# A change to a kernel

A Trainium2 kernel in raw Bass. Each change is traced through the code before it is run; then its result is given, and at the end why.

## The inputs

From the reference program:

~~~python
D_MODEL = 1024
BATCH = 1
SEQ = 1024
DEPTH = 1
DEC_BATCH = 1
DEC_SEQ = 256
PAST_LEN = 128
D_MIX = D_MODEL
HY_WIDTH = D_MIX // 2
HY_STREAMS = 3
SHORT_CONV = 3
FILT_BANDS = 16
FILT_EMB = 1 + 2 * FILT_BANDS
FILT_HIDDEN = 64
DECAY_TARGET = 1e-2
FAST_DECAY_PCT = 0.3
SLOW_DECAY_PCT = 1.5
N_HEADS = 8
QK_NOPE = 64
QK_ROPE = 32
QK_DIM = QK_NOPE + QK_ROPE
V_DIM = 64
MLA_WIDTH = N_HEADS * V_DIM
Q_LORA = 256
KV_LORA = 128
ROPE_THETA = 10000.0
Q_BLOCK = 128
D_FF = 4 * D_MODEL
PLE_DIM = 256
EPS = 1e-6
IN_COLS = HY_STREAMS * HY_WIDTH + Q_LORA + KV_LORA + QK_ROPE
kernel_name = "hymba_hyena_mla_encoder"
F32 = jnp.float32
~~~

## The kernel

This version passes the check below. Parts that the changes do not touch are left out, as marked.

~~~python
import math
from contextlib import ExitStack
import numpy as np
import concourse.bass as bass
from concourse import mybir
F32 = mybir.dt.float32
F32R = mybir.dt.float32r
ALU = mybir.AluOpType
ACT = mybir.ActivationFunctionType
AX = mybir.AxisListType
P = 128
D = 1024
LP, LS = 1024, 256
T = LP + LS
KD = D // P
HW = 512
CT = HW // P
NH, NOPE, ROPE, QK = 8, 64, 32, 96
DFF = 4096
PLE = 256
EPS = 1e-6
BANK = 512
# ... lines 23 to 32 stand in the diff
B_GATE = B_PLE + 2
B_END = B_GATE + 8
J_IN = 0
J_LAT = J_IN + 18
J_K = J_LAT + 3
J_ATT = J_K + 5
J_LT = J_ATT + 24
J_MIX = J_LT + 5
# ... lines 41 to 49 left out
PCOL, _n = {}, 0
for _name, _w in PARAMS:
    PCOL[_name] = _n
    _n += _w
NPARAM = _n
GROUPS = 10
class Steps:
    def __init__(self, eng, sem):
        self.eng, self.sem, self.start, self.count = eng, sem, 0, 0
    def did(self, ins):
        ins.then_inc(self.sem, 1)
        self.count += 1
    def settle(self, but=0):
        self.eng.wait_ge(self.sem, self.start + self.count - but)
    def link(self, ins):
        self.did(ins)
        self.settle()
    def enter(self, i, per):
        self.before, self.per = self.start + self.count, per
        self.start, self.count = i * per + self.before, 0
    def leave(self, times):
        assert self.count == self.per, (self.count, self.per)
        self.start, self.count = self.before + times * self.per, 0
def build(nc, A, OUT):
    with ExitStack() as ctx:
        def sem(name):
            return ctx.enter_context(nc.semaphore(name))
        SLAB = 212448
        ctx.enter_context(nc.sbuf_tensor("slab", [P, SLAB // 4], F32))
        BASE = 16512
        def at(name, cols, offset, dt=F32, parts=P):
            assert offset % 32 == 0 and offset + 4 * cols <= SLAB - 32, (name, offset + 4 * cols)
            return nc.alloc_sbuf_tensor_at(name, [parts, cols], dt, offset=BASE + offset)
        TB, GB = 4 * T, 4 * BANK
        PRM, LSUM, NMAX, CON, RING = 0, 384, 704, 736, 1760
        R1 = RING + 6 * 4096
        R2 = R1 + 16 * TB
        ZB = -(-CT * 4 * TZ // 32) * 32
        R3 = R2 + 2 * ZB
        R4 = R3 + 4 * TB
        prm = at("prm", NPARAM, PRM)
        lsum = at("lsum", 10 * NH, LSUM)
        nmax = at("nmax", 2, NMAX)
        con = at("con", 2 * P, CON)
        root = at("root", 20, R4 + 8 * TB)
        rinv = at("rinv", 20, R4 + 8 * TB + 96)
        gmax = at("gmax", 2, R4 + 8 * TB + 192)
        ones, ident = con[:, 0:P], con[:, P:2 * P]
# ... lines 98 to 119 stand in the diff
        XL = at("XL", KD * T, R1 + KD * TB, F32R)
        xst = at("xst", KD * T, R2)
# ... lines 122 to 131 left out
        Y = at("Y", 20 * BANK, R1)
        zT = at("zT", 10 * BANK, R1 + 20 * GB)
        yh = [at(f"yh{s}", 2 * BANK, R1 + 30 * GB + s * 2 * GB, F32R) for s in range(2)]
# ... lines 135 to 143 stand in the diff
        selq = con2[:, 0:1]
        selk = [con2[:, 8 * k:8 * k + 8] for k in range(1, 6)]
# ... lines 146 to 178 left out
        ps = ctx.enter_context(nc.psum_tensor("ps", [P, 8 * BANK], F32))
# ... lines 180 to 182 left out
        def bank(k, n=BANK):
            return ps[:, k * BANK:k * BANK + n]
        def sub(t, k):
            return t[:, k * P:(k + 1) * P]
        prm_in, filt_in, decay_in = sem("prm_in"), sem("filt_in"), sem("decay_in")
        w_in0, w_in1 = sem("w_in0"), sem("w_in1")
        w_loaded = [w_in0, w_in1]
        w_hi, w_lo = sem("w_hi"), sem("w_lo")
        mm_done, acc_free = sem("mm_done"), sem("acc_free")
        dve_step = sem("dve_step")
# ... lines 193 to 198 stand in the diff
        x_sq, x_sum, x_hi, x_lo, rms = sem("x_sq"), sem("x_sum"), sem("x_hi"), sem("x_lo"), sem("rms")
        z_ready, zt_mm, zt_ev, hy_done = sem("z_ready"), sem("zt_mm"), sem("zt_ev"), sem("hy_done")
        p_ready, p_hi, p_lo, inv_mm, inv_ev = [sem(n) for n in ("p_ready", "p_hi", "p_lo", "inv_mm", "inv_ev")]
        tab_in, con2_in, lat_n, lat_hi, lat_lo = [sem(n) for n in ("tab_in", "con2_in", "lat_n", "lat_hi", "lat_lo")]
        kr_t, kr_u, kr_s = sem("kr_t"), sem("kr_u"), sem("kr_s")
        c_sq, c_rt, c_f, c_hi, c_lo, v_hi = [sem(n) for n in ("c_sq", "c_rt", "c_f", "c_hi", "c_lo", "v_hi")]
        k_sq, k_rt, kinv_ready, headsel_ready = [sem(n) for n in ("k_sq", "k_rt", "kinv_ready", "headsel_ready")]
        diag_ready, lt_out = sem("diag_ready"), sem("lt_out")
        s_mm, s_max, s_exp, t_mm, t_hi, t_lo, pv_mm, o_cp, o_ev = [
            sem(n) for n in ("s_mm", "s_max", "s_exp", "t_mm", "t_hi", "t_lo", "pv_mm", "o_cp", "o_ev")]
        linv_ready, xr_in, pst_in = sem("linv_ready"), sem("xr_in"), sem("pst_in")
        ss_ready = sem("ss_ready")
        n_sq, n_sum, n_rt, n_f, n_hi, n_lo = [sem(n) for n in ("n_sq", "n_sum", "n_rt", "n_f", "n_hi", "n_lo")]
        h_v, h_hi, h_lo = sem("h_v"), sem("h_hi"), sem("h_lo")
        pp_sq, sig_used, y_done, y_out = sem("pp_sq"), sem("sig_used"), sem("y_done"), sem("y_out")
        block = ctx.enter_context(nc.Block())
# ... lines 215 to 217 left out
        def halves(s):
            return [(FIRST[s] + e, 4 * e, 4) for e in range(2)] if QT[s][1] < 8 else [(FIRST[s], 0, 2)]
        @block.sync
        def _(sp):
            def load_block(b, slot):
                sp.dma_start(wst[slot][:, :], A["wb"][bass.ds(b, 1)].rearrange("a p c -> p (a c)")
                             ).then_inc(w_loaded[slot], 16)
# ... lines 225 to 262 stand in the diff
                load_next(i * 2 + (B_ATT + 2), B_ATT % 2)
                load_next(i * 2 + (B_ATT + 3), (B_ATT + 1) % 2)
            load_next(B_OUT + 1, (B_OUT + 1) % 2)
            sp.wait_ge(o_ev, 40)
            sp.dma_start(X[:, :], A["xT"]).then_inc(xr_in, 16)
# ... lines 268 to 270 left out
            sp.wait_ge(h_lo, 32)
            for k in range(2):
                sp.dma_start(pst[k][:, :], tok(A["pT"], k)).then_inc(pst_in, 16)
# ... lines 274 to 278 left out
            with sp.Fori(0, KD) as m:
                sp.wait_ge(y_done, m + 1)
                sp.dma_start(OUT[:, bass.ds(m * T, T)], X[:, bass.ds(m * T, T)]).then_inc(y_out, 16)
            sp.wait_ge(y_out, 16 * KD)
        @block.scalar
        def _(act):
            fn = nc.scalar.activation
            def split(b, free=None, landed=None):
                act.wait_ge(w_loaded[b % 2], 16 * (b // 2 + 1) if landed is None else landed)
                if free is not None:
                    act.wait_ge(*free)
                fn(wh[b % 2][:, :], wst[b % 2][:, :], ACT.Copy).then_inc(w_hi, 1)
            def split_in(i, per, b, free):
                split(b, free, i * (8 * per) + 16 * (b // 2 + 1))
            def roots(job, n, done, cols=10, col=0, slot=None):
# ... lines 294 to 305 stand in the diff
                    act.wait_ge(kst_out[g % 2], 16 * (g // 2))
# ... lines 307 to 329 stand in the diff
            split(B_IN + 4, (mm_done, J_IN + 5))
            for k, t in enumerate([xsq, xss, kvsq]):
# ... lines 332 to 338 stand in the diff
            roots(J_LAT, P, n_rt, col=10)
            for t in range(10):
                act.wait_ge(zt_mm, t + 1)
                fn(zT[:, t * BANK:(t + 1) * BANK], bank(4 + t % 4), ACT.Copy).then_inc(zt_ev, 1)
# ... lines 343 to 373 stand in the diff
            def key_squares(pair):
                act.wait_ge(mm_done, J_K + pair + 1)
                fn(ksq[pair][:, :], acc(J_K + pair), ACT.Square).then_inc(k_sq, 1)
# ... lines 377 to 379 left out
            fn(cshift[64:96, :], crot[96:128, :], ACT.Copy).then_inc(kr_u, 1)
# ... lines 381 to 383 left out
            fn(kroped[96:128, :], kroped[64:96, :], ACT.Copy).then_inc(kr_u, 1)
# ... lines 385 to 395 left out
            with act.Fori(0, 4) as p:
# ... lines 397 to 407 left out
                def exponentials(s):
# ... lines 409 to 413 left out
                    fn(ex[s % 2][:, 0:n], ps[:, s % 2 * 1024:s % 2 * 1024 + n], ACT.Exp,
                       bias=nmax[:, s % 2:s % 2 + 1], scale=rinv[:, h * 10 + t:h * 10 + t + 1],
# ... lines 416 to 516 left out
            for m in range(KD):
# ... lines 518 to 524 left out
                fn(dsq[:, :], acc(j), ACT.Sigmoid).then_inc(acc_free, 1)
                if m == 0:
# ... lines 527 to 532 stand in the diff
            st = Steps(dve, dve_step)
            def split(b, slot):
                dve.wait_ge(w_hi, b + 1)
                V.tensor_tensor(wl[slot][:, :], wst[slot][:, :], wh[slot][:, :].bitcast(F32),
                                ALU.subtract).then_inc(w_lo, 1)
# ... lines 538 to 543 left out
            def tell(s):
                st.settle()
                dve.sem_inc(s, 1)
            def tt(o, a, b, op):
                st.did(V.tensor_tensor(o, a, b, op))
            def axpy(o, c, a, b, op=ALU.add):
                st.did(V.scalar_tensor_tensor(o, a, c, b, ALU.mult, op))
            def scale(o, a, c):
                st.did(V.tensor_scalar(o, a, c, None, ALU.mult))
# ... lines 553 to 582 stand in the diff
                    return tiles(y, {0: 0, 8: 1}[r] if r in (0, 8) else 4 + 2 * (r - 1) + im)
                A, S_, I_ = ALU.add, ALU.subtract, ALU.subtract
# ... lines 585 to 646 left out
                st.settle(but=2)
                tt(Y_(3, 1), t[7], t[5], A)
# ... lines 649 to 661 stand in the diff
            tt(t[1], k_[17], k_[19], ALU.add)
            tt(tiles(yfilt, 18), k_[16], k_[18], ALU.subtract)
            tt(tiles(yfilt, 19), k_[17], k_[19], ALU.subtract)
            st.settle()
            tt(tiles(yfilt, 2), t[0], t[1], ALU.add)
# ... lines 667 to 678 stand in the diff
                                       ALU.mult, ALU.subtract).then_inc(x_lo, 1)
                dve.wait_ge(x_sq, k + 1)
                if k == 0:
                    V.tensor_copy(xss[:, :], xsq[:, :]).then_inc(x_sum, 1)
# ... lines 683 to 703 stand in the diff
                dve.wait_ge(mm_done, J_IN + m + 3)
                if m == 2:
                    V.tensor_tensor(tok(lat, m), acc(J_IN + 2 + m), rx[:, :], ALU.mult).then_inc(lat_n, 1)
# ... lines 707 to 712 left out
            V.tensor_tensor(xsq[:, :], xsq[:, :], xss[:, :], ALU.add).then_inc(ss_ready, 1)
            for s in range(2):
                dve.wait_ge(kst_out[s], 16 * 5)
# ... lines 716 to 723 stand in the diff
                    w0, w1, w2, bias = [prm[:, bass.ds(i * 24 + (PCOL["conv"] + 4 * u + q), 1)] for q in range(4)]
# ... lines 725 to 729 left out
                    st.link(V.tensor_scalar(hc[:, :], hraw[:, 1:1 + TZ], w1, bias, ALU.mult, ALU.add))
                    st.link(V.scalar_tensor_tensor(hc[:, :], hraw[:, 0:TZ], w0, hc[:, :], ALU.mult, ALU.add))
# ... lines 732 to 739 stand in the diff
            dve.sem_inc(acc_free, 1)
            diagonal(kvsq, 10)
            for k in range(3):
                dve.wait_ge(mm_done, J_LAT + (2 if k < 2 else 3))
# ... lines 744 to 752 left out
            st.did(V.tensor_copy(Y[:, 18 * BANK:20 * BANK], zT[:, 8 * BANK:10 * BANK]))
            tell(y_ready)
# ... lines 755 to 799 stand in the diff
            I_ = lambda r: w[5 + 2 * (r - 1)]
# ... lines 801 to 1151 left out
        def _(pe):
            mm = nc.tensor.matmul
            def passes(out, terms, first=True, last=True):
                n = len(terms)
                for k, ((ah, al), (bh, bl)) in enumerate(terms):
                    mm(out, ah, bh, start=first and k == 0, stop=False)
                    mm(out, ah, bl, start=False, stop=False)
                    ins = mm(out, al, bh, start=False, stop=last and k == n - 1)
                return ins
            def weights_ready(b):
                pe.wait_ge(w_lo, b + 1)
# ... lines 1163 to 1165 left out
            def linear(j, jslot, slot, subs, xs, waits=()):
                slot_ready(j)
                for k, (s, (xh, xl)) in enumerate(zip(subs, xs)):
                    if waits:
                        pe.wait_ge(*waits[k])
                    for a, b in ((wh, xh), (wh, xl), (wl, xh)):
                        for o, n in TOKENS:
                            ins = mm(acc(jslot)[:, o:o + n], sub(a[slot], s), b[:, o:o + n],
# ... lines 1174 to 1176 left out
            def sums(j, jslot, squares, col=0, vec=None):
                for t in range(10):
                    ins = mm(acc(jslot)[:, col + t:col + t + 1], sub(squares, t), ones[:, 0:1] if vec is None else vec,
                             start=True, stop=True)
                return ins
            def spread_diagonal(j, n, d):
                slot_ready(j)
                pe.wait_ge(diag_ready, n)
                for o, w in TOKENS:
                    ins = mm(acc(j)[:, o:o + w], ones, d[:, o:o + w], start=True, stop=True)
                ins.then_inc(mm_done, 1)
            pe.wait_ge(filt_in, 64)
            pe.wait_ge(prm_in, 32)
# ... lines 1190 to 1220 stand in the diff
            linear(J_IN, J_IN, B_IN % 2, range(KD), xs, [(x_lo, k + 1) for k in range(KD)])
            pe.wait_ge(x_sum, KD)
# ... lines 1223 to 1237 left out
            sums(J_LAT, J_LAT, kvsq, col=10).then_inc(mm_done, 1)
# ... lines 1239 to 1242 left out
            for t in range(10):
                col = t * P + (t >= 8)
                if t >= 4:
                    pe.wait_ge(zt_ev, t - 3)
                for c in range(CT):
# ... lines 1248 to 1283 stand in the diff
            pe.wait_ge(lat_lo, 1)
            for pair in range(4):
# ... lines 1286 to 1289 left out
            for o, n in TOKENS:
                for k, t in enumerate(ksq + [krsq]):
                    ins = mm(acc(J_K + 4)[0:NH, o:o + n], selk[k], t[:, o:o + n], start=(k == 0), stop=(k == 4))
            ins.then_inc(mm_done, 1)
            pe.wait_ge(lat_lo, 3)
            pe.wait_ge(kr_u, 2)
            with pe.Fori(0, 4) as p:
# ... lines 1297 to 1304 left out
                for h in range(2):
                    slot_ready(jp(2 + h))
                    for o, n in TOKENS:
                        ins = mm(acc(J_ATT + 2 + h)[:, o:o + n], headsel[:, h * P:(h + 1) * P], kinv[:, o:o + n],
# ... lines 1309 to 1312 left out
                for h in range(2):
                    ins = sums(jp(4), J_ATT + 4, csq[h], col=10 * h, vec=selq)
# ... lines 1315 to 1317 left out
                for t in range(10):
                    ins = passes(acc(J_ATT + 5)[:, t * P:(t + 1) * P],
# ... lines 1320 to 1434 left out
def fft_tables():
    out = np.zeros((GROUPS, P, 1024))
    b = np.arange(P)[:, None]
    for g in range(GROUPS):
        n, R = (512, 4) if g in (1, 9) else (2048, 16)
        two = 2.0 / n
        if g >= 2:
            r = 1 if g == 9 else g - 1
            th = 2 * np.pi * b * (R * np.arange(P)[None, :] + r) / n
            c, s = np.cos(th), np.sin(th)
            out[g, :, 0:512] = np.concatenate([c, -s, -s, -c], 1)
            out[g, :, 512:] = two * np.concatenate([c.T, s.T, -s.T, c.T], 1)
        else:
            h = np.arange(64)[None, :]
            t0, t1 = 2 * np.pi * b * R * h / n, 2 * np.pi * b * (R * h + R // 2) / n
            m = [np.zeros((P, P)) for _ in range(4)]
            m[0][:, :64], m[1][:, 64:] = np.cos(t0), np.cos(t1)
            m[2][:, :64], m[3][:, 64:] = -np.sin(t0), -np.sin(t1)
            nyquist = (-1.0) ** b[:, 0]
            m[2][:, 0] = nyquist
            out[g, :, 0:512] = np.concatenate(m, 1)
            i = [np.zeros((P, P)) for _ in range(4)]
            i[0][:64], i[1][64:] = two * np.cos(t0.T), two * np.cos(t1.T)
            i[2][:64], i[3][64:] = -two * np.sin(t0.T), -two * np.sin(t1.T)
            i[0][0] = 1.0 / n
            i[2][0] = nyquist / n
            out[g, :, 512:] = np.concatenate(i, 1)
    return out.astype(np.float32)
def filter_constants():
    feats, decays = [], []
    for L in (LP, LS):
        t = np.linspace(0.0, 1.0, L, dtype=np.float32)[:, None]
        w = np.float32(2.0 * math.pi) * np.arange(L, dtype=np.float32)[:, None] / np.float32(L)
        f = np.linspace(1e-4, 15, 16, dtype=np.float32)[None, :]
        z = np.concatenate([t, np.cos(f * w), -np.sin(f * w)], axis=-1)
        deltas = np.abs(np.linspace(math.log(1e-2) / 0.3, math.log(1e-2) / 1.5, HW, dtype=np.float32))
# ... lines 1471 to 1477 stand in the diff
    pos = np.concatenate([np.arange(LP), np.arange(LS)]).astype(np.float32)
    inv = np.float32(10000.0) ** (-(2.0 * np.arange(16, dtype=np.float32)) / np.float32(ROPE))
# ... lines 1480 to 1484 left out
def selections():
    con = np.concatenate([np.ones((P, P)), np.eye(P)], 1)
# ... lines 1487 to 1493 left out
def subtiles(w):
    k, m = w.shape
# ... lines 1496 to 1505 stand in the diff
    cols = [w_in[:, a:b] for a, b in order] + [np.concatenate([both, both], 1)]
    for c in range(CT):
# ... lines 1508 to 1514 stand in the diff
            q = np.concatenate([q, q[:, 64:][:, SWAP]], 1)
            wb[B_ATT + 1 + 2 * p, 2 * h:2 * h + 2] = subtiles(q)[:, 0]
        kv = w_kv_b[:, 2 * p * P:(2 * p + 2) * P].reshape(P, 2, P)
        wb[B_ATT, p] = kv[:, :, 0:64].reshape(P, P)
# ... lines 1519 to 1526 left out
def parameters(p):
    out = np.zeros((P, NPARAM), np.float32)
    def put(name, cols):
        out[:cols.shape[0], PCOL[name]:PCOL[name] + cols.shape[1]] = cols
    for name, src in (("attn_norm", "attn_norm_w"), ("mlp_norm", "mlp_norm_w"), ("ple_norm", "ple_norm_w"),
                      ("hy_norm", "hy_out_norm_w"), ("mla_norm", "mla_out_norm_w"), ("q_a", "q_a_norm_w"),
                      ("kv_a", "kv_a_norm_w"), ("filt_bias", "filt_bias")):
# ... lines 1534 to 1538 left out
    put("q_norm", np.concatenate([q, q[64:][SWAP]])[:, None])
    put("k_norm", np.concatenate([k[:64], k[:64]])[:, None])
# ... lines 1541 to 1548 stand in the diff
    return np.ascontiguousarray(x.reshape(-1, P, T).transpose(1, 0, 2).reshape(P, -1))
def kernel(**inputs):
# ... lines 1551 to 1553 left out
    one = {k: v[0] for k, v in p.items()}
    feat, decay = filter_constants()
    tabq, tabk = rotary_tables()
    con, con2 = selections()
    arrays = {
        "xT": feature_major(one["x_prompt"], one["x_sample"]),
        "pT": feature_major(one["p_prompt"][0], one["p_sample"][0]),
        "wb": weight_blocks(one["w_in"], one["w_q_b"], one["w_kv_b"], one["w_out"], one["w_mlp1"],
# ... lines 1562 to 1572 stand in the diff
    y = run_bass_kernel_spmd(nc, [arrays], core_ids=[0]).results[0]["yT"]
    y = np.asarray(y).reshape(P, KD, T).transpose(2, 1, 0).reshape(T, D)
    return np.ascontiguousarray(y[:LP])[None], np.ascontiguousarray(y[LP:])[None]
~~~

## The check

Each version is built for the chip and then run in the instruction-level simulator with its race detector on. The run must end, and the outputs must be finite and agree with the reference within bounds. A version can fail by a data race, a semaphore race, a deadlock, NaN or inf, wrong values, a read of memory that it has not written, or a refusal by the build. The simulator fills memory that was never written with NaN and refuses most reads of bytes that still belong to an earlier tile. The race detector takes semaphore waits and drains, with what follows from them, as order. Queue order serves between TensorE's matmuls and transposes, except in the row-tile case below; on another engine it does not order a compute instruction's write after an earlier compute instruction's read, whatever the distance. It also counts as data races, when nothing orders them, two engines on one PSUM bank and 32-partition quadrant, reads included; two matmuls from different row tiles of one tiling mode into one bank and quadrant; and two Pool instructions in which different Q7 cores both read or both write the same 16 partitions, the cores being counted from each operand's start partition. A wait on an engine's compute instruction covers its earlier compute instructions. Most reads of SBUF or PSUM bytes last written under another tensor's name are refused, padding included.

## Change 1, to the kernel above

~~~diff
--- before.py
+++ after.py
@@ -23,10 +23,8 @@
 TOKENS = [(0, 512), (512, 512), (1024, 256)]
 TZ = T + 1
 SEG = [(0, 0, LP), (LP + 1, LP, LS)]
-B_FILT = 0
-B_IN = B_FILT + 5
-B_SPEC = B_IN + 16
-B_ATT = B_SPEC + 10
+B_IN = 0
+B_ATT = B_IN + 16
 B_OUT = B_ATT + 9
 B_MLP = B_OUT + 8
 B_PLE = B_MLP + 64
@@ -98,22 +96,26 @@
         wst = [at(f"wst{s}", 1024, RING + 4096 * s) for s in range(2)]
         wh = [at(f"wh{s}", 1024, RING + 4096 * (2 + s), F32R) for s in range(2)]
         wl = [at(f"wl{s}", 1024, RING + 4096 * (4 + s), F32R) for s in range(2)]
+        tables = [(wh[k // 2][:, k % 2 * BANK:(k % 2 + 1) * BANK], wl[k // 2][:, k % 2 * BANK:(k % 2 + 1) * BANK])
+                  for k in range(4)]
+        stage = [wst[k // 2][:, k % 2 * BANK:(k % 2 + 1) * BANK] for k in range(4)]
         def tok(t, k):
             return t[:, k * T:(k + 1) * T]
         def par(name, k=0):
             return prm[:, PCOL[name] + k:PCOL[name] + k + 1]
-        feat = at("feat", 2560, R1, parts=33)
-        farg = at("farg", 2560, R1 + 10240, parts=64)
-        frnd = at("frnd", 2560, R1 + 20480, parts=64)
-        fhid = at("fhid", 2560, R1 + 30720, parts=64)
+        feat = at("feat", T, R1, parts=66)
+        farg = at("farg", T, R1 + TB)
+        frnd = at("frnd", T, R1 + 2 * TB)
+        fhid = at("fhid", T, R1 + 3 * TB)
         decay = at("decay", 20 * BANK, R1 + 40960)
         kern = at("kern", 20 * BANK, R3)
         kst = [at(f"kst{s}", 2 * BANK, R3 + 40960 + 4096 * s) for s in range(2)]
-        fw1 = at("fw1", 64, R3 + 49152, parts=33)
-        fw2 = at("fw2", 64, R3 + 49408, parts=64)
-        fw3 = at("fw3", 1024, R3 + 49664, parts=64)
+        fw1 = at("fw1", P, R3 + 49152, parts=66)
+        fw2 = at("fw2", P, R3 + 49664)
+        fw3 = at("fw3", 1024, R3 + 50176)
         yfilt = at("yfilt", 20 * BANK, R1)
         ftmp = at("ftmp", 10 * BANK, R1 + 40960)
+        fsum = at("fsum", 8 * BANK, R1 + 61440)
         fyh = [at(f"fyh{s}", 2 * BANK, R1 + 61440 + 4096 * s, F32R) for s in range(2)]
         fyl = [at(f"fyl{s}", 2 * BANK, R1 + 69632 + 4096 * s, F32R) for s in range(2)]
         XH = at("XH", KD * T, R1, F32R)
@@ -135,9 +137,9 @@
         kfr = [at(f"kfr{s}", 2 * BANK, R1 + 34 * GB + s * 2 * GB) for s in range(2)]
         yl = [at(f"yl{s}", 2 * BANK, R4 + s * 2 * GB, F32R) for s in range(2)]
         btmp = at("btmp", 8 * BANK, R4 + 4 * GB)
-        pf = at("pf", 2 * BANK, R4 + 12 * GB)
-        ph = at("ph", 2 * BANK, R4 + 14 * GB, F32R)
-        pl = at("pl", 2 * BANK, R4 + 16 * GB, F32R)
+        pf = [at(f"pf{s}", 2 * BANK, R4 + (12 + 6 * s) * GB) for s in range(2)]
+        ph = [at(f"ph{s}", 2 * BANK, R4 + (14 - 6 * s) * GB, F32R) for s in range(2)]
+        pl = [at(f"pl{s}", 2 * BANK, R4 + (16 - 6 * s) * GB, F32R) for s in range(2)]
         om = x0c
         kroped, krsq, tabq = [at(n, T, R3 + k * TB) for k, n in enumerate(["kroped", "krsq", "tabq"])]
         con2 = at("con2", 560, R3 + 3 * TB)
@@ -193,6 +195,8 @@
         filt_mm, filt_arg, filt_sin, y_ready = sem("filt_mm"), sem("filt_arg"), sem("filt_sin"), sem("y_ready")
         kern_ev = sem("kern_ev")
         y_hi, y_lo, spec_mm, spec_free = sem("y_hi"), sem("y_lo"), sem("spec_mm"), sem("spec_free")
+        table_in = [sem(f"table_in{k}") for k in range(4)]
+        table_hi, table_lo = sem("table_hi"), sem("table_lo")
         kst_out0, kst_out1, kf_in0, kf_in1 = sem("kst_out0"), sem("kst_out1"), sem("kf_in0"), sem("kf_in1")
         kst_out, kf_in = [kst_out0, kst_out1], [kf_in0, kf_in1]
         x_in = [sem(f"x_in{k}") for k in range(KD)]
@@ -225,38 +229,50 @@
             def load_next(b, slot):
                 sp.wait_ge(w_lo, b - 1)
                 load_block(b, slot)
+            def load_forward(g):
+                if g >= 4:
+                    sp.wait_ge(table_lo, g - 3)
+                sp.dma_start(stage[g % 4], A["tab"][g][:, 0:BANK]).then_inc(table_in[g % 4], 16)
             sp.dma_start(feat[:, :], A["feat"]).then_inc(filt_in, 16)
             sp.dma_start(fw1[:, :], A["w1"]).then_inc(filt_in, 16)
             sp.dma_start(prm[:, :], A["prm"]).then_inc(prm_in, 16)
             sp.dma_start(fw2[:, :], A["w2"]).then_inc(filt_in, 16)
+            sp.dma_start(con[:, :], A["con"]).then_inc(prm_in, 16)
             sp.dma_start(fw3[:, :], A["w3"]).then_inc(filt_in, 16)
-            sp.dma_start(con[:, :], A["con"]).then_inc(prm_in, 16)
             sp.dma_start(decay[:, :], A["decay"]).then_inc(decay_in, 16)
-            load_block(0, 0)
-            load_block(1, 1)
+            for g in range(8):
+                load_forward(g)
             for k in range(KD):
                 sp.dma_start(tok(xst, k), tok(A["xT"], k)).then_inc(x_in[k], 16)
-            for b in range(2, 5):
-                load_next(b, b % 2)
             for g in range(GROUPS):
                 sp.wait_ge(spec_free, g + 1)
                 sp.dma_start(A["kf"][g], kst[g % 2][:, :]).then_inc(kst_out[g % 2], 16)
-            load_next(5, 1)
-            with sp.Fori(0, 8) as i:
-                load_next(i * 2 + 6, 0)
-                load_next(i * 2 + 7, 1)
+                if g < 2:
+                    load_forward(g + 8)
+                if g == 7:
+                    sp.wait_ge(table_lo, GROUPS)
+                    load_block(B_IN, 0)
+                    load_block(B_IN + 1, 1)
+            with sp.Fori(0, 7) as i:
+                load_next(i * 2 + (B_IN + 2), B_IN % 2)
+                load_next(i * 2 + (B_IN + 3), (B_IN + 1) % 2)
             for s in range(2):
                 sp.wait_ge(kst_out[s], 16 * 5)
             sp.wait_ge(mm_done, J_LAT)
+            sp.wait_ge(w_lo, 16)
             for g in range(GROUPS):
                 if g >= 2:
-                    sp.wait_ge(p_ready, g - 1)
+                    sp.wait_ge(table_lo, 2 * g + 9)
+                sp.dma_start(wst[g % 2][:, :], A["tab"][g]).then_inc(table_in[g % 2], 16)
+                if g >= 2:
+                    sp.wait_ge(spec_free, GROUPS + g - 1)
                 sp.dma_start(kfr[g % 2][:, :], A["kf"][g]).then_inc(kf_in[g % 2], 16)
-                load_next(g + B_SPEC + 1, g % 2)
+            sp.wait_ge(table_lo, 3 * GROUPS)
+            load_block(B_ATT, B_ATT % 2)
+            load_block(B_ATT + 1, (B_ATT + 1) % 2)
             sp.wait_ge(hy_done, 1)
             sp.dma_start(ctab[:, :], A["tabk"]).then_inc(tab_in, 16)
             sp.dma_start(ctab2[:, :], A["tabq"]).then_inc(tab_in, 16)
-            load_next(B_ATT + 1, (B_ATT + 1) % 2)
             sp.wait_ge(kr_t, 2)
             sp.dma_start(con2[:, :], A["con2"]).then_inc(con2_in, 16)
             with sp.Fori(0, 4) as i:
@@ -294,12 +310,9 @@
                 act.wait_ge(mm_done, job + 1)
                 fn(root[:, col:col + cols], acc(job if slot is None else slot)[:, col:col + cols], ACT.Sqrt,
                    bias=par("eps"), scale=1.0 / n).then_inc(done, 1)
-            act.wait_ge(prm_in, 32)
-            split(0)
             for layer in range(2):
                 act.wait_ge(filt_arg, layer + 1)
                 fn(fhid[:, :], farg[:, :], ACT.Sin).then_inc(filt_sin, 1)
-            split(1)
             def spectrum_out(g):
                 act.wait_ge(spec_mm, g + 1)
                 if g >= 2:
@@ -307,23 +320,21 @@
                 fn(kst[g % 2][:, :], ps[:, g % 2 * 1024:g % 2 * 1024 + 1024], ACT.Copy).then_inc(spec_free, 1)
             act.wait_ge(y_ready, 1)
             for g in range(GROUPS):
-                if g in (2, 4, 6):
-                    split(g // 2 + 1, (spec_mm, g))
                 if g >= 2:
                     act.wait_ge(spec_mm, g - 1)
                 fn(fyh[g % 2][:, :], yfilt[:, g * 1024:(g + 1) * 1024], ACT.Copy).then_inc(y_hi, 1)
                 if g >= 1:
                     spectrum_out(g - 1)
             spectrum_out(GROUPS - 1)
-            split(B_IN, (spec_mm, 8))
             act.wait_ge(spec_mm, GROUPS)
+            split(B_IN)
             for k in range(KD):
                 act.wait_ge(x_in[k], 16)
                 fn(tok(XH, k), tok(xst, k), ACT.Identity, scale=par("attn_norm", k)).then_inc(x_hi, 1)
                 if k >= 1:
                     act.wait_ge(x_sum, k)
                 fn(xsq[:, :], tok(xst, k), ACT.Square).then_inc(x_sq, 1)
-            split(B_IN + 1, (spec_mm, 10))
+            split(B_IN + 1)
             roots(J_IN + 1, D, n_rt)
             split(B_IN + 2, (mm_done, J_IN + 1))
             split(B_IN + 3, (mm_done, J_IN + 3))
@@ -332,7 +343,7 @@
                 act.wait_ge(lat_n, k + 1)
                 fn(t[:, :], tok(lat, k), ACT.Square).then_inc(n_sq, 1)
             split(B_IN + 5, (mm_done, J_IN + 6))
-            with act.Fori(0, 6) as i:
+            with act.Fori(0, 5) as i:
                 split_in(i, 2, B_IN + 6, (mm_done, i * 2 + (J_IN + 7)))
                 split_in(i, 2, B_IN + 7, (mm_done, i * 2 + (J_IN + 8)))
             roots(J_LAT, 256, n_rt)
@@ -343,31 +354,32 @@
             def y_part(g, slot, src):
                 act.wait_ge(spec_mm, g + (GROUPS - 1))
                 fn(yh[slot][:, :], src, ACT.Copy).then_inc(y_hi, 1)
-            def p_part(g):
+            def p_part(g, slot):
                 act.wait_ge(p_ready, g + 1)
-                if not isinstance(g, int) or g >= 1:
-                    act.wait_ge(inv_mm, g)
-                fn(ph[:, :], pf[:, :], ACT.Copy).then_inc(p_hi, 1)
+                if not isinstance(g, int) or g >= 2:
+                    act.wait_ge(inv_mm, g - 1)
+                fn(ph[slot][:, :], pf[slot][:, :], ACT.Copy).then_inc(p_hi, 1)
             def inverse_out(g, slot, dst):
                 act.wait_ge(inv_mm, g + 1)
                 fn(dst.rearrange("p (h c b) -> p h c b", h=2, c=CT),
                    ps[:, (4 + 2 * slot) * BANK:(6 + 2 * slot) * BANK].rearrange(
                        "p (c h b) -> p h c b", c=CT, h=2), ACT.Copy).then_inc(inv_ev, 1)
             act.wait_ge(y_ready, 2)
-            for g in range(2):
-                y_part(g, g, Y[:, g * 1024:(g + 1) * 1024])
-            p_part(0)
-            inverse_out(0, 0, Y[:, 0:1024])
-            with act.Fori(0, 4) as i:
+            for g in range(4):
+                y_part(g, g % 2, Y[:, g * 1024:(g + 1) * 1024])
+                if g >= 2:
+                    p_part(g - 2, g % 2)
+            with act.Fori(0, 3) as i:
                 for u in range(2):
-                    split_in(i, 2, B_SPEC + 2 + u, (inv_mm, i * 2 + (u + 1)))
-                    y_part(i * 2 + (2 + u), u, Y[:, bass.ds(i * 2048 + (2 + u) * 1024, 1024)])
-                    p_part(i * 2 + (1 + u))
-                    inverse_out(i * 2 + (1 + u), 1 - u, Y[:, bass.ds((i * 2 + (1 + u)) * 1024, 1024)])
-            split(B_ATT, (inv_mm, 9))
-            p_part(9)
-            inverse_out(9, 1, Y[:, 9 * 1024:10 * 1024])
-            split(B_ATT + 1, (inv_mm, 10))
+                    y_part(i * 2 + (4 + u), u, Y[:, bass.ds(i * 2048 + (4 + u) * 1024, 1024)])
+                    p_part(i * 2 + (2 + u), u)
+                    inverse_out(i * 2 + u, u, Y[:, bass.ds((i * 2 + u) * 1024, 1024)])
+            for g in range(8, 12):
+                if g < GROUPS:
+                    p_part(g, g % 2)
+                inverse_out(g - 2, g % 2, Y[:, (g - 2) * 1024:(g - 1) * 1024])
+            split(B_ATT)
+            split(B_ATT + 1)
             act.wait_ge(hy_done, 1)
             for k in (2, 0, 1):
                 fn(tok(LH, k), tok(lat, k), ACT.Copy).then_inc(lat_hi, 1)
@@ -527,6 +539,31 @@
                     roots(J_GATE + 1, D, n_rt)
                 if m < 6:
                     split(B_GATE + 2 + m, (mm_done, j + 1))
+        @block.gpsimd
+        def _(pool):
+            G = nc.gpsimd
+            def split(k, src, n):
+                th, tl = tables[k]
+                G.tensor_copy(th, src).then_inc(table_hi, 1)
+                pool.wait_ge(table_hi, n)
+                G.tensor_tensor(tl, src, th.bitcast(F32), ALU.subtract).then_inc(table_lo, 1)
+            for g in range(GROUPS):
+                pool.wait_ge(table_in[g % 4], 16 * (g // 4 + 1))
+                if g >= 4:
+                    pool.wait_ge(spec_mm, g - 3)
+                split(g % 4, stage[g % 4], g + 1)
+            pool.wait_ge(mm_done, J_LAT)
+            for g in range(GROUPS + 1):
+                if g < GROUPS:
+                    pool.wait_ge(table_in[g % 2], 16 * (3 + g // 2 + 1))
+                    if g >= 2:
+                        pool.wait_ge(spec_mm, GROUPS + g - 1)
+                    split(2 * (g % 2), wst[g % 2][:, 0:BANK], GROUPS + max(2 * g, 1))
+                if g >= 1:
+                    if g >= 3:
+                        pool.wait_ge(inv_mm, g - 2)
+                    split(2 * ((g - 1) % 2) + 1, wst[(g - 1) % 2][:, BANK:2 * BANK],
+                          min(GROUPS + 2 * g + 1, 3 * GROUPS))
         @block.vector
         def _(dve):
             V = nc.vector
@@ -553,30 +590,24 @@
             def tiles(t, k):
                 return t[:, k * BANK:(k + 1) * BANK]
             dve.wait_ge(prm_in, 32)
-            split(0, 0)
             ROUND = 1.5 * 2.0 ** 23
             C1 = 6.28125
             C2 = float(np.float32(2 * math.pi - C1))
-            C3 = float(np.float32(2 * math.pi - C1 - C2))
             PI = float(np.nextafter(np.float32(math.pi), np.float32(0)))
             for layer in range(2):
-                b = PCOL["filt_b1" if layer == 0 else "filt_b2"]
-                f = PCOL["filt_freq"]
+                bias, freq = par("filt_b1" if layer == 0 else "filt_b2"), par("filt_freq")
                 dve.wait_ge(filt_mm, layer + 1)
-                st.link(V.tensor_scalar(farg[:, :], ps[0:64, 0:2560], prm[0:64, b:b + 1], prm[0:64, f:f + 1],
-                                        ALU.add, ALU.mult))
+                st.link(V.tensor_scalar(farg[:, :], ps[:, 0:T], bias, freq, ALU.add, ALU.mult))
                 st.link(V.tensor_scalar(frnd[:, :], farg[:, :], 1 / (2 * math.pi), ROUND, ALU.mult, ALU.add))
                 st.link(V.tensor_scalar(frnd[:, :], frnd[:, :], ROUND, None, ALU.subtract))
-                for C in (C1, C2, C3):
+                for C in (C1, C2):
                     st.link(V.scalar_tensor_tensor(farg[:, :], frnd[:, :], -C, farg[:, :], ALU.mult, ALU.add))
                 V.tensor_scalar(farg[:, :], farg[:, :], PI, -PI, ALU.min, ALU.max).then_inc(filt_arg, 1)
-            split(1, 1)
             dve.wait_ge(decay_in, 16)
             for t in range(20):
                 dve.wait_ge(filt_mm, t + 3)
-                tt(tiles(kern, t), bank(6 + t % 2), tiles(decay, t), ALU.mult)
-                st.settle()
-                dve.sem_inc(kern_ev, 1)
+                V.tensor_tensor(tiles(kern, t), bank(t % 8), tiles(decay, t), ALU.mult).then_inc(kern_ev, 1)
+            dve.wait_ge(kern_ev, 20)
             C = [1.0, math.cos(math.pi / 8), math.cos(math.pi / 4), math.cos(3 * math.pi / 8)]
             def butterflies(s, d, tmp, y):
                 def Y_(r, im):
@@ -649,13 +680,11 @@
                 tt(Y_(5, 1), t[7], t[5], S_)
             k_ = [tiles(kern, t) for t in range(20)]
             for a in range(8):
-                tt(tiles(ftmp, a), k_[a], k_[a + 8], ALU.add)
-            st.settle()
+                tt(tiles(fsum, a), k_[a], k_[a + 8], ALU.add)
             for a in range(8):
+                st.settle(but=7)
                 tt(k_[a + 8], k_[a], k_[a + 8], ALU.subtract)
-            st.settle()
-            st.link(V.tensor_copy(kern[:, 0:8 * BANK], ftmp[:, 0:8 * BANK]))
-            butterflies(lambda a: k_[a], lambda a: k_[a + 8], ftmp, yfilt)
+            butterflies(lambda a: tiles(fsum, a), lambda a: k_[a + 8], ftmp, yfilt)
             st.settle()
             t = [tiles(ftmp, k) for k in range(2)]
             tt(t[0], k_[16], k_[18], ALU.add)
@@ -667,12 +696,10 @@
             tt(tiles(yfilt, 3), t[0], t[1], ALU.subtract)
             tell(y_ready)
             for g in range(GROUPS):
-                if g in (2, 4, 6):
-                    split(g // 2 + 1, (g // 2 + 1) % 2)
                 dve.wait_ge(y_hi, g + 1)
                 V.tensor_tensor(fyl[g % 2][:, :], yfilt[:, g * 1024:(g + 1) * 1024],
                                 fyh[g % 2][:, :].bitcast(F32), ALU.subtract).then_inc(y_lo, 1)
-            split(B_IN, 1)
+            split(B_IN, B_IN % 2)
             for k in range(KD):
                 dve.wait_ge(x_hi, k + 1)
                 V.scalar_tensor_tensor(tok(XL, k), tok(xst, k), par("attn_norm", k), tok(XH, k).bitcast(F32),
@@ -683,21 +710,21 @@
                 else:
                     dve.wait_ge(x_sum, k)
                     V.tensor_tensor(xss[:, :], xss[:, :], xsq[:, :], ALU.add).then_inc(x_sum, 1)
-            split(B_IN + 1, 0)
+            split(B_IN + 1, (B_IN + 1) % 2)
             dve.wait_ge(mm_done, J_IN + 1)
             st.did(V.tensor_copy(tok(lat, 0), acc(J_IN)))
             tell(acc_free)
             dve.wait_ge(n_rt, 1)
             diagonal(xsq)
             dve.sem_inc(acc_free, 1)
-            split(B_IN + 2, 1)
+            split(B_IN + 2, B_IN % 2)
             dve.wait_ge(mm_done, J_IN + 3)
             st.did(V.tensor_copy(tok(lat, 1), acc(J_IN + 2)))
             tell(acc_free)
             dve.wait_ge(mm_done, J_IN + 4)
             st.link(V.tensor_copy(rx[:, :], acc(J_IN + 3)))
             tell(acc_free)
-            split(B_IN + 3, 0)
+            split(B_IN + 3, (B_IN + 1) % 2)
             for k in range(2):
                 V.tensor_tensor(tok(lat, k), tok(lat, k), rx[:, :], ALU.mult).then_inc(lat_n, 1)
             for m in range(2, 4):
@@ -716,8 +743,7 @@
             st.did(V.memset(hraw[:, 0:1], 0.0))
             st.did(V.memset(hraw[:, LP + 1:LP + 2], 0.0))
             st.did(V.memset(hraw[:, TZ + 1:TZ + 2], 0.0))
-            with dve.Fori(0, 2) as i:
-                st.enter(i, 6 * 5 + 2)
+            for i in range(2):
                 for u in range(6):
                     tile = bass.ds(i * (2 * TZ) + u // 3 * TZ, TZ)
                     dst = [x1c[:, :], zc[:, tile], x0c[:, tile]][u % 3]
@@ -732,8 +758,8 @@
                     st.link(V.scalar_tensor_tensor(dst, hraw[:, 2:2 + TZ], w2, hc[:, :], ALU.mult, ALU.add))
                     if u % 3 == 1:
                         st.link(V.tensor_tensor(zc[:, tile], zc[:, tile], x1c[:, :], ALU.mult))
-                    split(i * 6 + (B_IN + 6 + u), (B_IN + u) % 2)
-                st.leave(2)
+                    if i * 6 + u < 10:
+                        split(i * 6 + (B_IN + 6 + u), (B_IN + u) % 2)
             tell(z_ready)
             dve.wait_ge(n_rt, 3)
             diagonal(xsq)
@@ -755,45 +781,56 @@
             def y_part(g, slot, src):
                 dve.wait_ge(y_hi, g + (GROUPS + 1))
                 V.tensor_tensor(yl[slot][:, :], src, yh[slot][:, :].bitcast(F32), ALU.subtract).then_inc(y_lo, 1)
-            def product(g, slot, landed, packed):
+            def product(g, slot, landed):
                 dve.wait_ge(kf_in[slot], landed)
                 dve.wait_ge(spec_mm, g + (GROUPS + 1))
                 zr, zi = bank(2 * slot), bank(2 * slot + 1)
                 kr, ki = tiles(kfr[slot], 0), tiles(kfr[slot], 1)
+                for k, (a, b) in enumerate([(zr, kr), (zi, ki), (zr, ki), (zi, kr)]):
+                    tt(tiles(btmp, k), a, b, ALU.mult)
+                tell(spec_free)
+            def product_sum(g, slot, packed):
                 q = [tiles(btmp, k) for k in range(4)]
-                tt(q[0], zr, kr, ALU.mult)
-                tt(q[1], zi, ki, ALU.mult)
-                tt(q[2], zr, ki, ALU.mult)
-                tt(q[3], zi, kr, ALU.mult)
-                tell(spec_free)
-                tt(tiles(pf, 0), q[0], q[1], ALU.subtract)
-                tt(tiles(pf, 1), q[2], q[3], ALU.add)
+                tt(tiles(pf[slot], 0), q[0], q[1], ALU.subtract)
+                tt(tiles(pf[slot], 1), q[2], q[3], ALU.add)
                 if packed:
                     st.settle()
-                    st.did(V.tensor_copy(pf[0:1, 0:BANK], q[0][0:1, :]))
-                    st.did(V.tensor_copy(pf[0:1, BANK:2 * BANK], q[1][0:1, :]))
+                    st.did(V.tensor_copy(pf[slot][0:1, 0:BANK], q[0][0:1, :]))
+                    st.did(V.tensor_copy(pf[slot][0:1, BANK:2 * BANK], q[1][0:1, :]))
                 tell(p_ready)
+            def product_lo(g, slot):
                 dve.wait_ge(p_hi, g + 1)
-                V.tensor_tensor(pl[:, :], pf[:, :], ph[:, :].bitcast(F32), ALU.subtract).then_inc(p_lo, 1)
-                dve.wait_ge(p_lo, g + 1)
+                if not isinstance(g, int) or g >= 2:
+                    dve.wait_ge(inv_mm, g - 1)
+                V.tensor_tensor(pl[slot][:, :], pf[slot][:, :], ph[slot][:, :].bitcast(F32), ALU.subtract
+                                ).then_inc(p_lo, 1)
             for g in range(2):
                 y_part(g, g, Y[:, g * 1024:(g + 1) * 1024])
-            product(0, 0, 16, True)
-            split(B_SPEC + 2, B_SPEC % 2)
-            y_part(2, 0, Y[:, 2048:3072])
-            product(1, 1, 16, True)
+            for g in range(2):
+                product(g, g, 16)
+                y_part(g + 2, g, Y[:, (g + 2) * 1024:(g + 3) * 1024])
+                product_sum(g, g, True)
+                if g:
+                    product_lo(g - 1, 0)
             with dve.Fori(0, 3) as i:
                 st.enter(i, 12)
                 for u in range(2):
-                    split(i * 2 + (B_SPEC + 3 + u), (B_SPEC + 1 + u) % 2)
-                    y_part(i * 2 + (3 + u), 1 - u, Y[:, bass.ds(i * 2048 + (3 + u) * 1024, 1024)])
-                    product(i * 2 + (2 + u), u, i * 16 + 32, False)
+                    product(i * 2 + (2 + u), u, i * 16 + 32)
+                    y_part(i * 2 + (4 + u), u, Y[:, bass.ds(i * 2048 + (4 + u) * 1024, 1024)])
+                    if u == 0:
+                        dve.wait_ge(p_lo, i * 2 + 1)
+                    else:
+                        dve.wait_ge(p_lo, i * 2 + 2)
+                    product_sum(i * 2 + (2 + u), u, False)
+                    product_lo(i * 2 + (1 + u), 1 - u)
                 st.leave(3)
-            split(B_SPEC + 9, (B_SPEC + 1) % 2)
-            y_part(9, 1, Y[:, 9 * 1024:10 * 1024])
-            product(8, 0, 80, False)
+            for g in range(8, GROUPS):
+                product(g, g % 2, 80)
+                dve.wait_ge(p_lo, g - 1)
+                product_sum(g, g % 2, False)
+                product_lo(g - 1, 1 - g % 2)
+            product_lo(9, 1)
             split(B_ATT, B_ATT % 2)
-            product(9, 1, 80, False)
             dve.wait_ge(inv_ev, 10)
             w = [tiles(Y, k) for k in range(20)]
             R_ = lambda r: w[4 + 2 * (r - 1)]
@@ -1190,31 +1227,31 @@
             for layer, (w, x) in enumerate([(fw1, feat), (fw2, fhid)]):
                 if layer:
                     pe.wait_ge(filt_sin, 1)
-                for n in range(5):
-                    ins = mm(ps[0:64, n * BANK:(n + 1) * BANK], w[:, :], x[:, n * BANK:(n + 1) * BANK],
-                             start=True, stop=True)
+                for o, n in TOKENS:
+                    ins = mm(ps[:, o:o + n], w[:, :], x[:, o:o + n], start=True, stop=True)
                 ins.then_inc(filt_mm, 1)
             pe.wait_ge(filt_sin, 2)
             for t in range(20):
-                back = t >= 8 and t < 16 or t >= 18
-                if t >= 2:
-                    pe.wait_ge(kern_ev, t - 1)
-                mm(bank(6 + t % 2), fhid[:, t * P:(t + 1) * P], fw3[:, BANK * back:BANK * back + BANK],
+                back, half = t >= 8 and t < 16 or t >= 18, t // 10
+                if t >= 8:
+                    pe.wait_ge(kern_ev, t - 7)
+                rows = slice(64 * half, 64 * half + 64)
+                mm(bank(t % 8), fhid[rows, (t % 10) * P:(t % 10 + 1) * P], fw3[rows, BANK * back:BANK * back + BANK],
                    start=True, stop=True).then_inc(filt_mm, 1)
-            def forward(q, slot, wslot, cols, yhi, ylo, free=True):
+            def forward(q, slot, table, n, yhi, ylo, free=True):
+                pe.wait_ge(table_lo, n)
                 pe.wait_ge(y_lo, q + 1)
                 if free:
                     pe.wait_ge(spec_free, q - 1)
+                th, tl = tables[table]
                 for h in range(2):
                     ins = passes(bank(2 * slot + h),
-                                 [((sub(wh[wslot], cols + 2 * h + k), sub(wl[wslot], cols + 2 * h + k)),
+                                 [((sub(th, 2 * h + k), sub(tl, 2 * h + k)),
                                    (yhi[:, k * BANK:(k + 1) * BANK], ylo[:, k * BANK:(k + 1) * BANK]))
                                   for k in range(2)])
                 return ins
             for g in range(GROUPS):
-                if g % 2 == 0:
-                    weights_ready(g // 2)
-                forward(g, g % 2, g // 2 % 2, 4 * (g % 2), fyh[g % 2], fyl[g % 2], g >= 2).then_inc(spec_mm, 1)
+                forward(g, g % 2, g % 4, g + 1, fyh[g % 2], fyl[g % 2], g >= 2).then_inc(spec_mm, 1)
             pe.wait_ge(spec_free, GROUPS)
             xs = [(tok(XH, k), tok(XL, k)) for k in range(KD)]
             weights_ready(B_IN)
@@ -1248,36 +1285,30 @@
                     ins = nc.tensor.transpose(bank(4 + t % 4)[:, c * P:(c + 1) * P],
                                               zc[:, c * TZ + col:c * TZ + col + P], ident)
                 ins.then_inc(zt_mm, 1)
-            def inverse(g, slot, wslot, first=False):
+            def inverse(g, slot, n):
+                pe.wait_ge(table_lo, n)
                 pe.wait_ge(p_lo, g + 1)
-                if not first:
+                if not isinstance(g, int) or g >= 2:
                     pe.wait_ge(inv_ev, g - 1)
+                th, tl = tables[2 * slot + 1]
                 for c in range(CT):
                     out = ps[:, (4 + 2 * slot + c // 2) * BANK + c % 2 * 256:][:, 0:256]
-                    ins = passes(out, [((ph[:, h * BANK + c * P:h * BANK + (c + 1) * P],
-                                         pl[:, h * BANK + c * P:h * BANK + (c + 1) * P]),
-                                        (wh[wslot][:, 512 + 256 * h:768 + 256 * h],
-                                         wl[wslot][:, 512 + 256 * h:768 + 256 * h])) for h in range(2)])
+                    ins = passes(out, [((ph[slot][:, h * BANK + c * P:h * BANK + (c + 1) * P],
+                                         pl[slot][:, h * BANK + c * P:h * BANK + (c + 1) * P]),
+                                        (th[:, 256 * h:256 * (h + 1)], tl[:, 256 * h:256 * (h + 1)]))
+                                       for h in range(2)])
                 ins.then_inc(inv_mm, 1)
-            def z_forward(g, slot):
-                forward(g + GROUPS, slot, (B_SPEC + slot) % 2, 0, yh[slot], yl[slot]).then_inc(spec_mm, 1)
-            weights_ready(B_SPEC)
-            z_forward(0, 0)
-            weights_ready(B_SPEC + 1)
-            z_forward(1, 1)
-            inverse(0, 0, B_SPEC % 2, True)
-            weights_ready(B_SPEC + 2)
-            z_forward(2, 0)
-            inverse(1, 1, (B_SPEC + 1) % 2, True)
+            def z_forward(g, slot, n):
+                forward(g + GROUPS, slot, 2 * slot, n, yh[slot], yl[slot]).then_inc(spec_mm, 1)
+            for g in range(4):
+                z_forward(g, g % 2, GROUPS + max(2 * g, 1))
+            inverse(0, 0, GROUPS + 3)
             with pe.Fori(0, 3) as i:
                 for u in range(2):
-                    weights_ready(i * 2 + (B_SPEC + 3 + u))
-                    z_forward(i * 2 + (3 + u), 1 - u)
-                    inverse(i * 2 + (2 + u), u, (B_SPEC + u) % 2)
-            weights_ready(B_SPEC + 9)
-            z_forward(9, 1)
-            inverse(8, 0, B_SPEC % 2)
-            inverse(9, 1, (B_SPEC + 1) % 2)
+                    z_forward(i * 2 + (4 + u), u, i * 4 + (GROUPS + 8 + 2 * u))
+                    inverse(i * 2 + (1 + u), 1 - u, i * 4 + (GROUPS + 5 + 2 * u))
+            for g in range(7, GROUPS):
+                inverse(g, g % 2, min(GROUPS + 3 + 2 * g, 3 * GROUPS))
             pe.wait_ge(inv_ev, GROUPS)
             lx = [(tok(LH, k), tok(LL, k)) for k in range(3)]
             weights_ready(B_ATT)
@@ -1471,7 +1502,8 @@
         d = np.exp(-t * deltas)
         feats.append(np.concatenate([z, z[::-1]]))
         decays.append(np.concatenate([d, d[::-1]]))
-    feat = np.ascontiguousarray(np.concatenate(feats).T, dtype=np.float32)
+    feat = np.concatenate(feats).reshape(2, T, 33).transpose(0, 2, 1).reshape(66, T)
+    feat = np.ascontiguousarray(feat, dtype=np.float32)
     decay = np.concatenate(decays).reshape(20, P, HW).transpose(1, 0, 2).reshape(P, 20 * HW)
     return feat, np.ascontiguousarray(decay, dtype=np.float32)
 def rotary_tables():
@@ -1496,10 +1528,7 @@
     return w.reshape(k // P, P, m // P, P).transpose(0, 2, 1, 3)
 SWAP = list(range(16, 32)) + list(range(0, 16))
 def weight_blocks(w_in, w_q_b, w_kv_b, w_out, w_mlp1, w_mlp2, w_ple_gate, w_ple_proj):
-    tabs = fft_tables()
     wb = np.zeros((B_END, 8, P, P), np.float32)
-    fwd = tabs[:, :, 0:512].reshape(5, 2, P, 4, P).transpose(0, 1, 3, 2, 4).reshape(5, 8, P, P)
-    wb[B_FILT:B_FILT + 5] = fwd
     kr = w_in[:, 1920:1952]
     both = np.concatenate([kr, kr[:, SWAP]], 1)
     order = [(1536, 1664), (1664, 1792), (1792, 1920)]
@@ -1508,7 +1537,6 @@
         for part in (1, 2, 0):
             cols.append(w_in[:, part * HW + c * P:part * HW + (c + 1) * P])
     wb[B_IN:B_IN + 16] = subtiles(np.concatenate(cols, 1)).transpose(1, 0, 2, 3)
-    wb[B_SPEC:B_SPEC + 10] = tabs.reshape(10, P, 8, P).transpose(0, 2, 1, 3)
     for p in range(4):
         for h in range(2):
             q = w_q_b[:, (2 * p + h) * QK:(2 * p + h + 1) * QK]
@@ -1541,8 +1569,12 @@
     kr = np.concatenate([k[64:], k[64:][SWAP]])
     put("kr_norm", np.concatenate([kr, kr])[:, None])
     for name, src in (("filt_b1", "filt_b1"), ("filt_freq", "filt_freq"), ("filt_b2", "filt_b2")):
-        put(name, p[src][:, None])
+        put(name, np.concatenate([p[src], p[src]])[:, None])
     out[:, PCOL["eps"]] = EPS
+    return out
+def twice(w):
+    out = np.zeros((2 * w.shape[0], 2 * w.shape[1]), np.float32)
+    out[:w.shape[0], :w.shape[1]] = out[w.shape[0]:, w.shape[1]:] = w
     return out
 def feature_major(a, b):
     x = np.concatenate([a, b], 0).T
@@ -1562,11 +1594,12 @@
                             one["w_mlp2"], one["w_ple_gate"], one["w_ple_proj"]),
         "prm": parameters(one), "con": con, "con2": con2, "tabq": tabq, "tabk": tabk,
         "feat": feat, "decay": decay,
-        "w1": np.ascontiguousarray(one["filt_w1"]), "w2": np.ascontiguousarray(one["filt_w2"]),
-        "w3": np.ascontiguousarray(one["filt_w3"]),
+        "w1": twice(one["filt_w1"]), "w2": twice(one["filt_w2"]),
+        "w3": np.concatenate([one["filt_w3"], one["filt_w3"]]), "tab": fft_tables(),
     }
     nc = bacc.Bacc("TRN2", target_bir_lowering=False, num_devices=1)
-    aps = {k: nc.dram_tensor(k, v.shape, F32, kind="ExternalInput").ap() for k, v in arrays.items()}
+    aps = {k: nc.dram_tensor(k, v.shape, F32, kind="ExternalInput").ap()
+           for k, v in arrays.items()}
     aps["kf"] = nc.dram_tensor("kf", (GROUPS, P, 1024), F32, kind="Internal").ap()
     out = nc.dram_tensor("yT", (P, KD * T), F32, kind="ExternalOutput").ap()
     build(nc, aps, out)
~~~

### Trace

1. The hunks, in order.
- Constants: `B_IN = 0`, `B_ATT = 16`, and later blocks move down by 15, so slot parity flips.
- Layout: `tables`/`stage` as halves of `wh`, `wl`, `wst`; `feat`, `farg`, `frnd`, `fhid` T wide; `fw1`..`fw3` resized; `fsum` new; `pf`, `ph`, `pl` doubled.
- Semaphores: `table_in0..3`, `table_hi`, `table_lo`.
- sync: tables loaded by `load_forward`, then full tables in the z phase; the input loop has 7 trips.
- scalar: table splits go; `p_part` gets a slot.
- gpsimd: new block splitting the tables.
- vector: packed filter, `fsum`, static conv loop, product cut in three.
- tensor: packed filter on 8 banks, `forward`/`inverse` on `tables`.
- host: packed features and weights, `tab` input.

2. Bytes, with TB=5120 and R2=R1+81920. `fhid` ends at R1+20480. `decay` is R1+40960..81920. `fsum` is R1+61440..77824, inside `decay` and over `fyh`/`fyl`. `fw3` ends at R3+54272, below `root` at R3+61440. With GB=2048, in R4: `btmp` 4-12, `ph1` 8-10, `pl1` 10-12, `pf0` 12-14, `ph0` 14-16, `pl0` 16-18, `pf1` 18-20. `pf1` ends at R4+40960, exactly where `root` starts. `product` uses only `btmp` tiles 0-3, 4-8 GB, so `ph1`/`pl1` do not meet live products. Lines 122 to 131 are left out, so other owners of 18-20 GB cannot be listed.

3. Filter data. `feat` is 2560x33, reshaped to (66, 1280): rows 0-32 hold tokens 0-1279, rows 33-65 the rest. `twice` makes block-diagonal 66x128 and 128x128 weights; `w3` is stacked to 128 rows. Biases are doubled over 128 partitions. `filt_in` gets four loads, 64; `prm_in` gets two, 32. Each matmul is at most 512 columns, one bank. Tile t=10 reads `fhid` rows 64-127, column 0, which is token 1280. Correct.

4. Does the row-tile change race? Tiles 0-9 use rows 0-63, tiles 10-19 rows 64-127. The Trainium skill's PSUM page names two row tiles on one bank and quadrant as a collision. Tile 10 goes to bank 2, last used by tile 2; it waits `kern_ev` 3, the multiply that waited `filt_mm` 5, hence tile 2. Tile 16 in bank 0 waits `kern_ev` 9, after tile 8. Tile 19 in bank 3 waits 12. Tiles 9 and 10 lie in banks 1 and 2. Before tile 0, `filt_sin` 2 follows the vector read of banks 0-2. `pe.wait_ge(kern_ev, t - 7)` closes it.

5. Range reduction without `C3`: `C2` is 2π−6.28125 in fp32, off by about 1e-10 per turn, and the clamp to PI stays. Too small to matter. The removed scalar wait on `prm_in` is covered by `filt_arg`, after the vector engine waited 32.

6. `fsum`. `dve.wait_ge(kern_ev, 20)` covers all kernel tiles and all `decay` reads. After eight sums, a=0 settles to 8−7=1, the sum that read `k_[8]`; a=7 settles to 15−7=8, so every `fsum` tile is written. The eight differences are still open when `butterflies` begins. Does it read them before a settle? Its first lines, 585 to 646, are left out; the count already secures `s`, and `d` depends on a settle there. No fault is printed. `fyh` over `fsum` is written after `tell(y_ready)`.

7. First table phase. Load 4 waits `table_lo` 1; pool g=4 waits `table_in[0]` 32 and `spec_mm` 1, forward 0 done with `tables[0]`. Load 8 waits `table_lo` 5; pool g=9 waits `table_in[1]` 48 and `spec_mm` 6. `forward` waits `table_lo` g+1. At most one load per `table_in` is outstanding, as load g+4 follows pool's use of g. Pool's copy and subtract are split by `pool.wait_ge(table_hi, n)`, the wait the Trainium skill's GPSIMD page asks for when cores differ. All operands are SBUF, start at partition 0. No cycle: load 7 needs only `table_lo` 4.

8. Hand-over to weights. At g=7 sync waits `table_lo` 10 before blocks 0 and 1, so pool has read the staging. Scalar's `split(B_IN)` follows `spec_mm` 10, freeing `wh`. Sync loads 2..15 in seven trips; scalar splits 6 blocks plus 5x2; vector's `i * 6 + u < 10` gives 6..15. All reach 16. Block 16 needs `w_loaded[0]` 144: eight loads before it plus its own. The static conv loop needs no `enter`/`leave`. Some slot expressions at 707-712 and 1223-1237 are left out; the printed ones use `B_IN`, `B_ATT`, `B_OUT` parity, except `load_block(B_IN, 0)` and `load_block(B_IN + 1, 1)`, which agree with it as `B_IN` is 0.

9. z-phase counts. Pool's `table_hi` starts at 10: forward 0 is 11, forward 1 12, inverse 0 13, forward 2 14, inverse 1 15; g=9 gives 28 and 29; g=10 gives 30, min(31,30). Tensor waits: z 0..3 at 11, 12, 14, 16; loop z 4 at 18, inverse 1 at 15; i=2, u=1: z 9 at 28, inverse 6 at 25. Inverses 7..9 at 27, 29, 30. Load g waits 2g+9: g=2, 13, the last half of table 0. `table_in[0]` was 48, and the wait for g=0 is 64. All match. Sync's `mm_done` 18 and `w_lo` 16 free `wst`, and pool's `mm_done` 18 frees `wh`/`wl`.

10. z-phase reuse. Forward table g waits `spec_mm` 10+g−1, forward g−2 done. Inverse table g−1 waits `inv_mm` g−2, inverse g−3 done. `pf` for g=2 waits `p_lo` 1, whose subtract followed `p_hi` 1. In the loop 2i+1 and 2i+2 name g−2 for both u; g=9 waits 8. `ph` and `pl` for g wait `inv_mm` g−1. `kfr` load g waits `spec_free` 10+g−1, product g−2. `btmp` reuse follows `tell(p_ready)`. `st.enter(i, 12)`: two trips of 4+2 operations, 12.

11. Is there a cycle? Tensor: F0 F1 F2 F3 I0 F4 I1 ... F9 I6 I7 I8 I9. F4 needs load 4, which needs `table_lo` 17, pool's inverse 2 split, which needs I0, earlier in the queue. I0 needs the low part of product 0, issued after sum 1, which needs F1 only, plus y 2 and y 3. y 3 needs F1; F3 needs `spec_free` 12 and table 16, split before inverse 2. Middle: load 6 needs I2; I2 needs low 2, after sum 3, product 3 and `kfr` 3, all ahead. Scalar's p 3 needs I1; I1 sits after F4, which needs y 4, already issued. Tail: p 8 needs `inv_mm` 7 and sum 8; I8 needs output 6, right after p 8; p 9 needs I7, which needs output 5. Low 9 needs `inv_mm` 8. Each chain points backward.

12. After the phase. Scalar splits `B_ATT` after output 9, hence `inv_mm` 10. Sync waited `table_lo` 30 before reloading `wst`. Vector's `split(B_ATT, ...)` waits `w_hi` 17, which does not depend on it. Inverse columns `256 * h` of the half match tab columns 512+256h.

13. No printed line gives a fault. The riskiest new access is pool rewriting `wh`/`wl` halves under matmuls, closed by `pool.wait_ge(spec_mm, GROUPS + g - 1)` and `pool.wait_ge(inv_mm, g - 2)`. What remains is the unseen start of `butterflies`, the unseen slots, and 18-20 GB. The forecast is a pass.

Verdict before the run: it passes the check (chance of passing: 77 in 100).

### Result

The version passed the check.

## Why change 1 passed

A near version was refused by the build:

~~~text
ValueError: only gpsimd can initiate dmas that cast (dtypes that differ, or float32r to float32r), but attempted to cast in_=AP(tensor=DRamTensorHandle(name='tab', shape=VecI64([40, 128, 512]), dtype=dt.float32r, base_partition=0, manual_sbuf_range=None, manual_base_name=None, donated_from=None), offset=0, ap=[[512, 128], [1, 512]], const_val=None, runtime_checks=(), dep_tracking_offset=None) to out=AP(tensor=SBTensorHandle(name='wh0_58', shape=VecI64([128, 1024]), dtype=dt.float32r, base_partition=0, manual_sbuf_range=(26464, 30560), manual_base_name='wh0', donated_from=None), offset=0, ap=[[1024, 128], [1, 512]], const_val=None, runtime_checks=(), dep_tracking_offset=None)
[cut]
~~~

From that version to this one (the hunks that bear on the fault; 7 others are left out):

~~~diff
--- before.py
+++ after.py
@@ -99,4 +99,5 @@
         tables = [(wh[k // 2][:, k % 2 * BANK:(k % 2 + 1) * BANK], wl[k // 2][:, k % 2 * BANK:(k % 2 + 1) * BANK])
                   for k in range(4)]
+        stage = [wst[k // 2][:, k % 2 * BANK:(k % 2 + 1) * BANK] for k in range(4)]
         def tok(t, k):
             return t[:, k * T:(k + 1) * T]
@@ -228,8 +230,8 @@
                 sp.wait_ge(w_lo, b - 1)
                 load_block(b, slot)
-            def load_table(g, k, inverse):
-                for part in range(2):
-                    sp.dma_start(tables[k][part], A["tab"][4 * g + 2 * inverse + part]
-                                 ).then_inc(table_in[k], 16)
+            def load_forward(g):
+                if g >= 4:
+                    sp.wait_ge(table_lo, g - 3)
+                sp.dma_start(stage[g % 4], A["tab"][g][:, 0:BANK]).then_inc(table_in[g % 4], 16)
             sp.dma_start(feat[:, :], A["feat"]).then_inc(filt_in, 16)
             sp.dma_start(fw1[:, :], A["w1"]).then_inc(filt_in, 16)
@@ -257,16 +260,15 @@
                 sp.wait_ge(kst_out[s], 16 * 5)
             sp.wait_ge(mm_done, J_LAT)
-            for g in range(GROUPS + 1):
-                if g < GROUPS:
-                    if g >= 2:
-                        sp.wait_ge(spec_mm, GROUPS + g - 1)
-                    load_table(g, 2 * (g % 2), False)
-                    if g >= 2:
-                        sp.wait_ge(spec_free, GROUPS + g - 1)
-                    sp.dma_start(kfr[g % 2][:, :], A["kf"][g]).then_inc(kf_in[g % 2], 16)
-                if g >= 1:
-                    if g >= 3:
-                        sp.wait_ge(inv_mm, g - 2)
-                    load_table(g - 1, 2 * ((g - 1) % 2) + 1, True)
+            sp.wait_ge(w_lo, 16)
+            for g in range(GROUPS):
+                if g >= 2:
+                    sp.wait_ge(table_lo, 2 * g + 9)
+                sp.dma_start(wst[g % 2][:, :], A["tab"][g]).then_inc(table_in[g % 2], 16)
+                if g >= 2:
+                    sp.wait_ge(spec_free, GROUPS + g - 1)
+                sp.dma_start(kfr[g % 2][:, :], A["kf"][g]).then_inc(kf_in[g % 2], 16)
+            sp.wait_ge(table_lo, 3 * GROUPS)
+            load_block(B_ATT, B_ATT % 2)
+            load_block(B_ATT + 1, (B_ATT + 1) % 2)
             sp.wait_ge(hy_done, 1)
             sp.dma_start(ctab[:, :], A["tabk"]).then_inc(tab_in, 16)
@@ -538,4 +540,29 @@
                 if m < 6:
                     split(B_GATE + 2 + m, (mm_done, j + 1))
+        @block.gpsimd
+        def _(pool):
+            G = nc.gpsimd
+            def split(k, src, n):
+                th, tl = tables[k]
+                G.tensor_copy(th, src).then_inc(table_hi, 1)
+                pool.wait_ge(table_hi, n)
+                G.tensor_tensor(tl, src, th.bitcast(F32), ALU.subtract).then_inc(table_lo, 1)
+            for g in range(GROUPS):
+                pool.wait_ge(table_in[g % 4], 16 * (g // 4 + 1))
+                if g >= 4:
+                    pool.wait_ge(spec_mm, g - 3)
+                split(g % 4, stage[g % 4], g + 1)
+            pool.wait_ge(mm_done, J_LAT)
+            for g in range(GROUPS + 1):
+                if g < GROUPS:
+                    pool.wait_ge(table_in[g % 2], 16 * (3 + g // 2 + 1))
+                    if g >= 2:
+                        pool.wait_ge(spec_mm, GROUPS + g - 1)
+                    split(2 * (g % 2), wst[g % 2][:, 0:BANK], GROUPS + max(2 * g, 1))
+                if g >= 1:
+                    if g >= 3:
+                        pool.wait_ge(inv_mm, g - 2)
+                    split(2 * ((g - 1) % 2) + 1, wst[(g - 1) % 2][:, BANK:2 * BANK],
+                          min(GROUPS + 2 * g + 1, 3 * GROUPS))
         @block.vector
         def _(dve):
@@ -1581,5 +1599,5 @@
     }
     nc = bacc.Bacc("TRN2", target_bir_lowering=False, num_devices=1)
-    aps = {k: nc.dram_tensor(k, v.shape, F32R if k == "tab" else F32, kind="ExternalInput").ap()
+    aps = {k: nc.dram_tensor(k, v.shape, F32, kind="ExternalInput").ap()
            for k, v in arrays.items()}
     aps["kf"] = nc.dram_tensor("kf", (GROUPS, P, 1024), F32, kind="Internal").ap()
~~~

The easiest place to break was how the tables reach `wh` and `wl`, which are declared `F32R`. The near version's `load_table` sent them there straight from `sp` with `sp.dma_start(tables[k][part], ...)`, and declared `tab` as `F32R`. The build refused it: "only gpsimd can initiate dmas that cast (dtypes that differ, or float32r to float32r)", naming `tab` as source and `wh0` as destination.

The rule comes from the message. The Trainium skill's DMA page agrees: a float32r source is read as float32, so a float32r destination always casts, and a cast needs a DMA issued from GpSimd.

Here every array is `F32`, and `sp.dma_start(stage[g % 4], A["tab"][g][:, 0:BANK])` moves it into `wst`, whose `at` call takes the default `F32`. The later `sp.dma_start(wst[g % 2][:, :], A["tab"][g])` has the same types, so no DMA casts. The rounding is done by a compute instruction, `G.tensor_copy(th, src)`, and `G.tensor_tensor(tl, src, th.bitcast(F32), ALU.subtract)` gives the rest.

The staging and the rounding are kept in order by `pool.wait_ge(table_hi, n)`, `pool.wait_ge(spec_mm, GROUPS + g - 1)`, `pool.wait_ge(inv_mm, g - 2)` and sync's `table_lo` waits.

On a chip. No chip run of this version is shown, and a pass in the simulator leaves that open.

The trace in hindsight. The forecast was right. Steps 7, 9, 10 and 11 carried it; their semaphore counts recount correctly, such as `2 * g + 9` giving 13 at g=2 and the last `table_hi` target of 30. No step compared the data types of the new table DMAs, the point on which the near version was refused; of the operands, step 7 checked only memory and start partition.

Step 5 is false in "off by about 1e-10 per turn": the constant is about 0.001935, so fp32 rounding errs by at most 2^-34, about 5.8e-11. Its conclusion stands.

Steps 2, 6 and 8 rested partly on left-out lines: owners of 18-20 GB, the start of `butterflies`, and some slots. The pass settles these for the check.

To carry over. When a change moves a load into a `float32r` buffer, compare the data types of both ends of each DMA and its issuing engine: a float32r destination counts as a cast even from float32r. If the load is staged in float32 and rounded by an engine, recount the waits that guard the staging and the rounded buffer.
